# A change to a kernel

A Trainium2 kernel in raw Bass for eight cores. Each change is traced through the code before it is run; then its result is given, and at the end why.

## The inputs

From the reference program:

~~~python
D_MODEL = 1024
BATCH = 8
SEQ = 2048
DEPTH = 1
DEC_BATCH = 128
DEC_SEQ = 4
PAST_LEN = 16384
PAGE_SIZE = 128
N_META = 16
POOL_WINDOWS = (2, 4, 8, 16)
N_POOL_GROUPS = len(POOL_WINDOWS)
POOL_W = D_MODEL // 2
POOL_GC = POOL_W // N_POOL_GROUPS
POOL_BUF = max(POOL_WINDOWS) - 1
CONV_W = D_MODEL - POOL_W
CONV_HEADS = 4
CONV_K = 3
CONV_BUF = CONV_K - 1
MIX_W = POOL_W + CONV_W
IN_W = POOL_W + 3 * CONV_W
D_FF = 4 * D_MODEL
EPS = 1e-6
kernel_name = "hymba_pool_shortconv_decode_step"
def setup_inputs(seed: int = 0) -> dict:
    key = jax.random.key(seed)
    ks = jax.random.split(key, 16)
    f32 = jnp.float32
    n = lambda k, s, sc: jax.random.normal(k, s, f32) * sc
    return {
        "x_prompt": n(ks[0], (BATCH, SEQ, D_MODEL), 1.0),
        "x_sample": n(ks[1], (DEC_BATCH, DEC_SEQ, D_MODEL), 1.0),
        "state_pool": n(ks[2], (DEPTH, DEC_BATCH, POOL_BUF, POOL_W), 1.0),
        "state_conv": n(ks[3], (DEPTH, DEC_BATCH, CONV_BUF, CONV_W), 1.0),
        "meta_tokens": n(ks[4], (N_META, D_MODEL), 1.0),
        "norm1_g": 1.0 + n(ks[5], (DEPTH, D_MODEL), 0.05),
        "w_in": n(ks[6], (DEPTH, D_MODEL, IN_W), D_MODEL ** -0.5),
        "pool_w": n(ks[7], (DEPTH, N_POOL_GROUPS, POOL_GC, POOL_GC), POOL_GC ** -0.5),
        "pool_scale": 1.0 + n(ks[8], (DEPTH, POOL_W), 0.1),
        "conv_w": n(ks[9], (DEPTH, CONV_K, CONV_W), CONV_K ** -0.5),
        "w_out": n(ks[10], (DEPTH, MIX_W, D_MODEL), MIX_W ** -0.5),
        "norm2_g": 1.0 + n(ks[11], (DEPTH, D_MODEL), 0.05),
        "w1": n(ks[12], (DEPTH, D_MODEL, D_FF), D_MODEL ** -0.5),
        "w2": n(ks[13], (DEPTH, D_FF, D_MODEL), D_FF ** -0.5),
        "final_g": 1.0 + n(ks[14], (D_MODEL,), 0.05),
    }
~~~

## The kernel

This version passes the check below. Parts that the changes do not touch are left out, as marked.

~~~python
import contextlib
import numpy as np
import concourse.bass as bass
import concourse.mybir as mybir
from concourse.bass_utils import run_bass_kernel_spmd
F32 = mybir.dt.float32
BF16 = mybir.dt.bfloat16
U8 = mybir.dt.uint8
ALU = mybir.AluOpType
AF = mybir.ActivationFunctionType
N_CORES = 8
D = 1024
SEQ = 2048
NMETA = 16
NSEQ_S = 16
TS = 4
NS = NSEQ_S * TS
EPS = 1e-6
POOL_WIN = (2, 4, 8, 16)
PROMPT_COLS = (448, 464, 464, 448, 224)
NG = len(PROMPT_COLS)
LAST = NG - 1
SKIP = tuple(NMETA if g == 0 else 0 for g in range(NG))
CSKIP = tuple(NMETA - 2 if g == 0 else 0 for g in range(NG))
SCOLS = tuple(NS if g == LAST else 0 for g in range(NG))
M_OUT = tuple(PROMPT_COLS[g] + SCOLS[g] for g in range(NG))
N_IN = tuple(SKIP[g] + M_OUT[g] for g in range(NG))
NB = max(N_IN)
H = 16
UL = H + max(PROMPT_COLS)
NBLK = 4
NSTEP = NBLK * NG
TM = M_OUT[LAST] // 2
class Engine:
    def __init__(self, queue):
        self.queue = queue
        self.passed = {}
    def wait_ge(self, sem, count):
        if count > self.passed.get(id(sem), 0):
            self.queue.wait_ge(sem, count)
            self.passed[id(sem)] = count
def build_nc():
    nc = bass.Bass("TRN2", target_bir_lowering=False)
    def din(name, shape):
        return nc.dram_tensor(name, list(shape), F32, kind="ExternalInput").ap()
    def dout(name, shape):
        return nc.dram_tensor(name, list(shape), F32, kind="ExternalOutput").ap()
# ... lines 48 to 62 left out
    TOTAL = 212736
    big = nc.alloc_sbuf_tensor("big", [128, TOTAL], U8)
    cur = [0]
    def carve(nbytes, dt, pattern=None, at=None, **kw):
        if at is None:
            off = cur[0]
            cur[0] += (nbytes + 63) // 64 * 64
        else:
            off = at
        assert off + nbytes <= TOTAL, (off, nbytes)
        v = big[:, off:off + nbytes].bitcast(dt)
        if pattern:
            v = v.rearrange(pattern, **kw)
        return v
    X_OFF, X = [], []
# ... lines 78 to 84 left out
    CST = carve(40 * 4, F32)
# ... lines 86 to 90 left out
    PSC = carve(4 * 4, F32)
    ONES = carve(128 * 2, BF16)
    ONES32 = carve(128 * 4, F32)
    ZERO = carve(16 * 4, F32)
    WS = carve(4 * 4, F32)
    R0 = cur[0]
    WIN = [carve(8 * 512 * 2, BF16, "p (c k e) -> p c k e", c=4, k=8) for _ in range(4)]
    WOUT_OFF = cur[0]
    WOUT = carve(8 * 1024 * 2, BF16, "p (k e) -> p k e", k=8)
    R2 = cur[0]
    UB = carve(4 * UL * 4, F32, "p (c n) -> p c n", c=4)
    UBS_OFF = cur[0]
    UBS = carve(4 * 304 * 4, F32, "p (c n) -> p c n", c=4)
    ZB = carve(4 * UL * 4, F32, "p (c n) -> p c n", c=4)
    ZBS = carve(4 * 96 * 4, F32, "p (c n) -> p c n", c=4)
    PT = [carve(UL * 4, F32) for _ in range(2)]
    R2_END = cur[0]
    MD_OFF = cur[0]
    MD = [carve(8 * NB * 2, BF16, "p (k n) -> p k n", k=8) for _ in range(2)]
    CV_OFF = cur[0]
# ... lines 111 to 113 left out
    CVL = carve(4 * M_OUT[LAST] * 4, F32, "p (t n) -> p t n", t=4, at=CV_OFF)
    SQ = [carve(2 * NB * 4, F32, "p (t n) -> p t n", t=2) for _ in range(2)]
    ACC = carve(2 * NB * 4, F32, "p (t n) -> p t n", t=2)
    HI = carve(NB * 2, BF16)
    LO = carve(NB * 2, BF16)
    RS = carve(NB * 4, F32)
    PWF = carve(512 * 4, F32, "p (g c) -> p g c", g=4, at=H2_OFF[4])
    PWS = carve(512 * 2, BF16, "p (g c) -> p g c", g=4, at=H2_OFF[4] + 2048)
    CT = carve(4 * NB * 4, F32, "p (c n) -> p c n", c=4, at=H2_OFF[2])
    STG = [carve(4096, F32, "p (k n) -> p k n", k=2, at=o) for o in [X_OFF[2] + 4096 * j for j in range(3)] + [X_OFF[3] + 8192]]
    U1 = carve(4 * UL * 4, F32, "p (c n) -> p c n", c=4, at=X_OFF[3])
    assert 4 * NB * 4 <= 8 * N_IN[2] * 2 and 4 * UL * 4 <= 8192 <= 8 * N_IN[3] * 4 - 4096
    RSD = [[carve(NB * 4, F32, at=X_OFF[4] + (2 * g + j) * NB * 4) for j in range(2)] for g in range(2)]
# ... lines 127 to 131 left out
    RB = [carve(2 * NB * 4, F32, "p (t n) -> p t n", t=2, at=MD_OFF + 8 * NB * 2 + i * 2 * NB * 4) for i in range(2)]
    OUT = [carve(8 * TM * 4, F32, "p (k n) -> p k n", k=8, at=H2_OFF[i]) for i in range(2)]
    WIN0K = WIN[0].rearrange("p c k e -> p (c k e)").rearrange("p (k c e) -> p k c e", k=8, c=4)
    SQ4 = (SQ[0], SQ[1], ACC, CV0)
    psall = nc.alloc_psum_tensor("psall", [128, 4096], F32).ap()
    PSP = [psall[:, i * 1024:(i + 1) * 1024].rearrange("p (t n) -> p t n", t=2) for i in range(4)]
    def ubuf(g):
        return U1 if g == 1 else UB
    def cvbuf(g, p):
        return CVL[:, 2 * p:2 * p + 2, :] if g == LAST else (CV0, CV1)[p]
    def xcols(g, k0, k1):
        return X[g][:, k0:k1, SKIP[g]:]
    def four(kind, i):
        return [(kind, i, p) for p in range(4)]
    def two(kind, g):
        return [(kind, g, p) for p in range(2)]
    ROUND = (two("u", 0) + two("u", 1) + two("c", 0) + two("h", 0) + [("c", 1, 0), ("b", 0, 0), ("c", 1, 1), ("b", 0, 1)] + two("h", 1) + four("o", 0)
# ... lines 149 to 153 left out
    PLACE = {unit: i for i, unit in enumerate(ROUND)}
    def pair(kind, g, p):
        return PLACE[kind, g, p] % 3
    def norm_src(v, k0, k1):
        return X[v][:, k0:k1, :] if v < 5 else xcols(v % 5, k0, k1)
    def norm_n(v):
        return N_IN[v] if v < 5 else M_OUT[v % 5]
    def norm_dst(v, k):
        g = v % 5
        return H2[g][:, k:k + 1, :] if v < 5 else H2[g][:, k:k + 1, SKIP[g]:] if v < 10 else xcols(g, k, k + 1)
    def norm_gain(v):
        return (g1T, g2T, fgT)[v // 5]
    def chain(v):
        return 5 * (v - 2)
    def taps(g):
        return 4 * min(g, 2) + 3 * max(g - 2, 0)
    SQUARE_V = (0, 5, 70, 74, 76, 80)
    with contextlib.ExitStack() as st:
        def sem(name):
            return st.enter_context(nc.semaphore(name))
        cst_in, pwf_in, sp_in, sc_in = sem("cst_in"), sem("pwf_in"), sem("sp_in"), sem("sc_in")
        x_in = [[sem("x%d_%d_in" % (g, j)) for j in range(4)] if g < 2 else sem("x%d_in" % g) for g in range(NG)]
        win0_in = [sem("win0_%d_in" % j) for j in range(4)]
# ... lines 177 to 185 left out
        f_full, d_full, t_full, stat_full, fold_full = sem("f_full"), sem("d_full"), sem("t_full"), sem("stat_full"), sem("fold_full")
# ... lines 187 to 195 left out
        sq_done, sum_chain, hi_done, ln_done, rs_done, applied = sem("sq_done"), sem("sum_chain"), sem("hi_done"), sem("ln_done"), sem("rs_done"), sem("applied")
# ... lines 197 to 199 left out
        def emptied(kind, g, p):
            if kind == "u":
                return (u_out_v, 2 * g + p + 1) if g < 2 else (u_out_a, 2 * (g - 2) + p + 1) if g < LAST else (us_out, p + 1)
            if kind == "c":
                return (c_out_v, 2 * g + p + 1) if g < 2 else (c_out_a, 2 * (g - 2) + p + 1) if g < LAST else (cs_out, p + 1)
            if kind == "h":
                return z_done, 2 * g + p + 1
            if kind == "b":
                return y_done, 2 * g + p + 1
            return {"o": x_mixed, "f": relu_done, "d": x_added}[kind], 4 * g + p + 1
        def hidden(i):
            on_v = sum(v <= i for v in SQUARE_V)
            return (squared_v, on_v) if i in SQUARE_V else (squared_a, i + 1 - on_v)
        @block.sync
        def _(queue):
# ... lines 215 to 232 left out
            L = H + PROMPT_COLS[LAST]
# ... lines 234 to 241 left out
            def store(g, j):
                e.wait_ge(applied, 8 * (8 + g) + 2 * j + 2)
                queue.dma_start(out=yg[g][j], in_=xcols(g, 2 * j, 2 * j + 2)).then_inc(y_out, 16)
# ... lines 245 to 260 left out
        def _(queue):
            e = Engine(queue)
            def claim(kind, g, p):
                i = PLACE[kind, g, p]
                if i >= 3:
                    e.wait_ge(*emptied(*ROUND[i - 3]))
                return PSP[i % 3]
            def warm(n):
                for _ in range(n):
                    queue.matmul(out=PSP[2][:, 1, 0:128], lhsT=ONES, rhs=ONES, start=True, stop=True)
            def gained(g, k):
                if g == 0:
                    e.wait_ge(gained_v, k + 1)
                elif k in (1, 4, 6):
                    e.wait_ge(gained_v, 9 + (1, 4, 6).index(k))
                else:
                    e.wait_ge(gained_a, 1 + (0, 2, 3, 5, 7).index(k))
            def first_stat(j):
                e.wait_ge(first_sum, j + 1)
                ins = queue.matmul(out=PSP[3][:, 0, 0:N_IN[0]], lhsT=ONES32, rhs=SQ4[j][:, 0, 0:N_IN[0]], start=(j == 0), stop=(j == 3))
                if j == 3:
                    ins.then_inc(stat_full, 1)
            def u_step(g, j):
                if g == 0:
                    e.wait_ge(cast_v, j + 1)
                    e.wait_ge(cast_a, j + 1)
                for c in range(4):
                    ps = claim("u", g, c // 2) if j == 0 and c % 2 == 0 else PSP[pair("u", g, c // 2)]
                    for k in (2 * j, 2 * j + 1):
                        gained(g, k)
                        ins = queue.matmul(out=ps[:, c % 2, 0:N_IN[g]], lhsT=WIN0K[:, k, c, :], rhs=H2[g][:, k, :], start=(k == 0), stop=(k == 7))
                    if j == 3 and c % 2 == 1:
                        ins.then_inc(u_full, 1)
            def stat(v):
                n = norm_n(v)
                e.wait_ge(sum_chain, chain(v) + 5)
                if v < 4:
                    e.wait_ge(wout_folded, 4)
                else:
                    e.wait_ge(applied, 8 * (v - 4) + 8)
                queue.matmul(out=PSP[3][:, v % 2, 0:n], lhsT=ONES, rhs=HI[:, 0:n], start=True, stop=False)
                queue.matmul(out=PSP[3][:, v % 2, 0:n], lhsT=ONES, rhs=LO[:, 0:n], start=False, stop=True).then_inc(stat_full, 1)
            def fold(q):
                e.wait_ge(pws_set, q + 1)
                e.wait_ge(wout_in[0], 16)
                if q == 0:
                    e.wait_ge(rs_done, 4)
                else:
                    e.wait_ge(wout_folded, q)
                for t in range(2):
                    ins = queue.matmul(out=PSP[3][:, t, :], lhsT=PWS[:, q, :], rhs=WOUT[:, q, t * 512:(t + 1) * 512], start=True, stop=True)
                ins.then_inc(fold_full, 1)
# ... lines 313 to 377 left out
            def down(i, p):
                b, g = divmod(i, NG)
                n = M_OUT[g]
                ps = claim("d", i, p)
                for t in range(2):
                    d = 2 * p + t
                    for f in range(8):
                        e.wait_ge(w2_in[b % 2][f // 4], 16 * (b // 2 + 1))
                        e.wait_ge(*hidden(4 * i + f // 2))
                        ins = queue.matmul(out=ps[:, t, 0:n], lhsT=W2B[b % 2][:, f, d * 128:(d + 1) * 128], rhs=A2[i % 2][:, f, 0:n],
                                           start=(f == 0), stop=(f == 7))
                ins.then_inc(d_full, 1)
            def tail_up(half, p):
                lo, h = half * TM, p // 2
                ps = claim("f", NSTEP - 1 + half, p)
                for t in range(2):
                    f = 2 * (p % 2) + t
                    for k in range(8):
                        ins = queue.matmul(out=ps[:, t, 0:TM], lhsT=W1H[1][h][:, k, f * 128:(f + 1) * 128], rhs=H2[LAST][:, k, lo:lo + TM],
                                           start=(k == 0), stop=(k == 7))
                ins.then_inc(f_full, 1)
# ... lines 399 to 413 left out
            def tail_stat(half):
                out = PSP[2][:, half, 0:TM]
                parts = (CV0, SQ[0], SQ[1]) if half else (CV0, SQ[1])
                for i, part in enumerate(parts):
                    if half == 0:
                        e.wait_ge(t_sum, 2)
                        e.wait_ge(t_sq, 4)
                    else:
                        e.wait_ge(*((t_sum, 3), (t_sq, 7), (t_sq, 8))[i])
                    for t in range(2):
                        ins = queue.matmul(out=out, lhsT=ONES32, rhs=part[:, t, 0:TM], start=(i + t == 0), stop=(i == len(parts) - 1 and t == 1))
                ins.then_inc(stat_full, 1)
            e.wait_ge(ones_set, 1)
            warm(60)
# ... lines 428 to 436 left out
            queue.matmul(out=PSP[3][:, 1, 0:N_IN[1]], lhsT=ONES32, rhs=SQ4[0][:, 0, 0:N_IN[1]], start=True, stop=False)
            queue.matmul(out=PSP[3][:, 1, 0:N_IN[1]], lhsT=ONES32, rhs=SQ4[3][:, 0, 0:N_IN[1]], start=False, stop=True).then_inc(stat_full, 1)
            for p in range(2):
                in_proj("c", 0, p, c_full)
# ... lines 441 to 516 left out
        def add_squares(e, queue, v, j):
            n = norm_n(v)
            e.wait_ge(sum_chain, chain(v) + j - 1)
            e.wait_ge(sq_done, 4 * (v - 2) + SQ_AT[v][j])
            if j == 1:
                e.wait_ge(sq_done, 4 * (v - 2) + SQ_AT[v][0])
            queue.tensor_tensor(out=ACC[:, :, 0:n], in0=ACC[:, :, 0:n], in1=SQ[j % 2][:, :, 0:n], op=ALU.add).then_inc(sum_chain, 1)
        def fold_sum(e, queue, v):
            n = norm_n(v)
            e.wait_ge(sum_chain, chain(v) + 3)
            queue.tensor_tensor(out=ACC[:, 0, 0:n], in0=ACC[:, 0, 0:n], in1=ACC[:, 1, 0:n], op=ALU.add).then_inc(sum_chain, 1)
        def low_part(e, queue, v):
            n = norm_n(v)
            e.wait_ge(hi_done, v - 1)
            e.wait_ge(stat_full, v)
            queue.tensor_tensor(out=LO[:, 0:n], in0=ACC[:, 0, 0:n], in1=HI[:, 0:n], op=ALU.subtract).then_inc(sum_chain, 1)
        def conv_rms(e, queue, g, c):
            n = M_OUT[g]
            cv = cvbuf(g, c // 2)[:, c % 2, 0:n]
            e.wait_ge(tap[c], taps(g) + 3)
            e.wait_ge(rs_done, 2 * g + 1)
            queue.tensor_tensor(out=cv, in0=cv, in1=RSD[g][0][:, SKIP[g]:SKIP[g] + n], op=ALU.mult).then_inc(tap[c], 1)
        def pool0(e, queue, g):
            u, L = ubuf(g), H + PROMPT_COLS[g]
            u_there(e, g, 0)
            if g >= 2:
                e.wait_ge(o_full, 4 * (g - 2) + 4)
            queue.tensor_tensor(out=MD[g % 2][:, 0, 0:PROMPT_COLS[g]], in0=u[:, 0, H - 1:L - 1], in1=u[:, 0, H:L], op=ALU.subtract).then_inc(pool0_done, 1)
        def u_there(e, g, p):
            e.wait_ge(*(u_out_v, 2 * g + p + 1) if g < 2 else (u_out_a, 2 * (g - 2) + p + 1))
            if g:
                e.wait_ge(u_halo, 2 * (g - 1) + p + 1)
        SPOOL = (0, 1, 5, 10)
        def spool_add(e, queue, c, level):
            L, Hh, step = 304, 240, 16 << level
            lo = Hh - (POOL_WIN[c] - 2) * 16 + 16 * sum(2 << i for i in range(level))
            src = UBS[:, c, :] if level == 0 else PT[(level - 1) % 2]
            e.wait_ge(us_out, c // 2 + 1)
            e.wait_ge(sp_in, 16)
            e.wait_ge(spool, SPOOL[c] + level)
            if level < 2 and (level - c) % 2:
                e.wait_ge(pool_done, 12 + c)
            queue.tensor_tensor(out=PT[level % 2][:, lo:L], in0=src[:, lo:L], in1=src[:, lo - step:L - step], op=ALU.add).then_inc(spool, 1)
        SQ_AT = {v: {0: 1, 1: 2, 2: 3, 3: 4} for v in range(2, 14)}
        for v in (3, 4, 5, 6, 7):
# ... lines 562 to 576 left out
        def _(queue):
            e = Engine(queue)
            def gain(g, k):
                e.wait_ge(cst_in, 16)
                e.wait_ge(x_in[g][k // 2], 16)
                queue.tensor_scalar(out=H2[g][:, k:k + 1, :], in0=X[g][:, k:k + 1, :], scalar1=g1T[:, k:k + 1], scalar2=None, op0=ALU.mult).then_inc(gained_v, 1)
            def halves(g, j, sq, after=0):
                n = N_IN[g]
                t = SQ4[j]
                e.wait_ge(first_sq, sq)
                e.wait_ge(first_sum, after)
                queue.tensor_tensor(out=t[:, 0, 0:n], in0=t[:, 0, 0:n], in1=t[:, 1, 0:n], op=ALU.add).then_inc(first_sum, 1)
            def add_square(j, sq, after):
                n = N_IN[1]
                e.wait_ge(first_sq, sq)
                e.wait_ge(first_sum, after)
                queue.tensor_tensor(out=SQ4[0][:, :, 0:n], in0=SQ4[0][:, :, 0:n], in1=SQ4[j][:, :, 0:n], op=ALU.add).then_inc(first_sum, 1)
            def cast_win0(k):
                e.wait_ge(win0_in[k // 2], 16)
                queue.tensor_copy(out=WIN0K[:, k].rearrange("p c e -> p (c e)"), in_=STG[k // 2][:, k % 2, :]).then_inc(cast_v, 1)
            def scaled_out(g, p, dst, lo, hi, off, power, done):
                kind = "u" if done is u_out_v else "c"
                r = RSD[g][power - 1][:, lo:hi]
                e.wait_ge(rs_done, 2 * g + power)
                queue.tensor_tensor(out=dst, in0=PSP[pair(kind, g, p)][:, :, lo - off:hi - off], in1=r.unsqueeze(1).to_broadcast([128, 2, hi - lo]),
                                    op=ALU.mult).then_inc(done, 1)
            def u_out(g, p):
                lo, n = (0 if g == 0 else H), N_IN[g]
                e.wait_ge(u_full, 2 * g + p + 1)
                if g == 1:
                    e.wait_ge(cast_a, 4)
                scaled_out(g, p, ubuf(g)[:, 2 * p:2 * p + 2, lo:lo + n], 0, n, 0, 1, u_out_v)
            def c_out(g, p):
                n = N_IN[g]
                e.wait_ge(c_full, 2 * g + p + 1)
                if g == 0:
                    scaled_out(0, p, ZB[:, 2 * p:2 * p + 2, CSKIP[0]:n], CSKIP[0], n, CSKIP[0], 2, c_out_v)
                else:
                    scaled_out(1, p, CT[:, 2 * p:2 * p + 2, 0:n], 0, n, 0, 2, c_out_v)
            def z_out(g, p):
                c0, lo, n = 2 * p, (0 if g == 0 else H) + CSKIP[g], PROMPT_COLS[g] + SKIP[g] - CSKIP[g]
                ps = PSP[pair("h", g, p)]
                z = ZB[:, c0:c0 + 2, lo:lo + n]
                e.wait_ge(h_full, 2 * g + p + 1)
                e.wait_ge(*(c_out_v, 2 * g + p + 1) if g < 2 else (c_out_a, 2 * (g - 2) + p + 1))
                if g:
                    e.wait_ge(z_halo[c0], g)
                    e.wait_ge(z_halo[c0 + 1], g)
                y = CT[:, c0:c0 + 2, 0:n] if g == 1 else z
                ins = queue.tensor_tensor(out=z, in0=ps[:, :, 0:n], in1=y, op=ALU.mult)
                if SCOLS[g]:
                    zs = ZBS[:, c0:c0 + 2, 32:96]
                    e.wait_ge(cs_out, p + 1)
                    ins = queue.tensor_tensor(out=zs, in0=ps[:, :, n:n + NS], in1=zs, op=ALU.mult)
                ins.then_inc(z_done, 1)
            def scan0(c):
                w, i = POOL_WIN[c], c - 1
                e.wait_ge(zero_set, 1)
                e.wait_ge(u_out_v, c // 2 + 1)
                if i >= 2:
                    e.wait_ge(pool_done, i - 1)
                    e.wait_ge(ws_kept, i - 1)
                queue.tensor_tensor_scan(out=PT[i % 2][:, H - w:H], data0=UB[:, c, H - w:H], data1=ZERO[:, 0:w], initial=0.0,
                                         op0=ALU.add, op1=ALU.subtract).then_inc(scan0_done, 1)
            def scan(g, c):
                w, L, i = POOL_WIN[c], H + PROMPT_COLS[g], 3 * g + c - 1
                u = ubuf(g)[:, c, :]
                s = PT[i % 2]
                u_there(e, g, c // 2)
                if g == 0:
                    e.wait_ge(scan0_done, c)
                    first = s[:, H - 1:H]
                else:
                    e.wait_ge(ws_kept, i - 2)
                    if g < LAST or c == 1:
                        e.wait_ge(ws_kept, i - 1)
                    e.wait_ge(pool_done, i - 1)
                    first = WS[:, c:c + 1]
                if g == LAST and c > 1:
                    e.wait_ge(spool, SPOOL[c])
                queue.tensor_tensor_scan(out=s[:, H:L], data0=u[:, H:L], data1=u[:, H - w:L - w], initial=first, op0=ALU.add, op1=ALU.subtract).then_inc(scan_done, 1)
            def pool(g, c):
                w, L, i = POOL_WIN[c], H + PROMPT_COLS[g], 3 * g + c - 1
                e.wait_ge(scan_done, i + 1)
                if g >= 2:
                    e.wait_ge(o_full, 4 * (g - 2) + 4)
                queue.scalar_tensor_tensor(out=MD[g % 2][:, c, 0:L - H], in0=ubuf(g)[:, c, H:L], scalar=-float(w), in1=PT[i % 2][:, H:L],
                                           op0=ALU.mult, op1=ALU.add).then_inc(pool_done, 1)
            def spool0():
                e.wait_ge(us_out, 1)
                e.wait_ge(sp_in, 16)
                e.wait_ge(o_full, 12)
                queue.tensor_tensor(out=MD[0][:, 0, PROMPT_COLS[LAST]:M_OUT[LAST]], in0=UBS[:, 0, 224:288], in1=UBS[:, 0, 240:304], op=ALU.subtract).then_inc(spool, 1)
            def spool_end(c):
                levels = c + 1
                e.wait_ge(spool, SPOOL[c] + levels + 1)
                queue.tensor_tensor(out=MD[0][:, c, PROMPT_COLS[LAST]:M_OUT[LAST]], in0=PT[(levels - 1) % 2][:, 240:304], in1=PT[levels % 2][:, 240:304],
                                    op=ALU.add).then_inc(spool, 1)
            def conv_tap(g, c, j):
                n = PROMPT_COLS[g]
                cv = cvbuf(g, c // 2)[:, c % 2, 0:n]
                e.wait_ge(tap[c], taps(g) + j)
                queue.scalar_tensor_tensor(out=cv, in0=ZB[:, c, H - 2 + j:H - 2 + j + n], scalar=cw[:, j, c:c + 1], in1=cv, op0=ALU.mult, op1=ALU.add).then_inc(tap[c], 1)
            def conv_stap(c, j):
                n = PROMPT_COLS[LAST]
                cv = CVL[:, c, n:n + NS]
                e.wait_ge(stap[c], j)
                queue.scalar_tensor_tensor(out=cv, in0=ZBS[:, c, 16 * j:16 * j + NS], scalar=cw[:, j, c:c + 1], in1=cv, op0=ALU.mult, op1=ALU.add).then_inc(stap[c], 1)
            def y_out_pair(g, p):
                c0, n = 2 * p, M_OUT[g]
                e.wait_ge(b_full, 2 * g + p + 1)
                for c in (c0, c0 + 1):
                    e.wait_ge(tap[c], taps(g + 1))
                    if g == LAST:
                        e.wait_ge(stap[c], 3)
                if g >= 2:
                    e.wait_ge(o_full, 4 * (g - 2) + 4)
                queue.tensor_tensor(out=MD[g % 2][:, 4 + c0:6 + c0, 0:n], in0=PSP[pair("b", g, p)][:, :, 0:n], in1=cvbuf(g, p)[:, :, 0:n], op=ALU.mult).then_inc(y_done, 1)
            def add_mixed(g, p):
                x = xcols(g, 2 * p, 2 * p + 2)
                e.wait_ge(o_full, 4 * g + p + 1)
                queue.tensor_tensor(out=x, in0=PSP[pair("o", g, p)][:, :, 0:M_OUT[g]], in1=x, op=ALU.add).then_inc(x_mixed, 1)
            def add_mlp(i, p):
                g = i % NG
                x = xcols(g, 2 * p, 2 * p + 2)
                e.wait_ge(d_full, 4 * i + p + 1)
                queue.tensor_tensor(out=x, in0=PSP[pair("d", i, p)][:, :, 0:M_OUT[g]], in1=x, op=ALU.add).then_inc(x_added, 1)
# ... lines 704 to 716 left out
            def square(i, p, m, lo, n):
                e.wait_ge(relu_done, 4 * i + p + 1)
                free_a2(e, i, p)
                r = RB[p % 2][:, :, 0:n]
                queue.tensor_tensor(out=A2[m][:, 2 * p:2 * p + 2, lo:lo + n], in0=r, in1=r, op=ALU.mult).then_inc(squared_v, 1)
            def tail_add(half, p):
                i = 4 * half + p
                x = X[LAST][:, 2 * p:2 * p + 2, half * TM:half * TM + TM]
                e.wait_ge(t_full, i + 1)
                queue.tensor_tensor(out=x, in0=PSP[p % 2][:, :, 0:TM], in1=x, op=ALU.add).then_inc(t_added, 1)
            def tail_scale(half, j):
                y = OUT[half][:, 4 * j:4 * j + 4, :]
                e.wait_ge(t_rs, half + 1)
                e.wait_ge(t_gain_a, 8 + 4 if half else 4 * j + 4)
                if half and j:
                    e.wait_ge(t_gain_p, 4)
                queue.tensor_tensor(out=y, in0=y, in1=PSP[2][:, half, 0:TM].unsqueeze(1).to_broadcast([128, 4, TM]), op=ALU.mult).then_inc(t_scaled, 1)
            queue.memset(ONES, 1.0 / D).then_inc(ones_set, 1)
            queue.memset(ONES32, 1.0 / D).then_inc(ones32_set, 1)
            queue.memset(ZERO, 0.0).then_inc(zero_set, 1)
# ... lines 737 to 849 left out
            conv_tap(2, 2, 2)
            conv_tap(2, 3, 2)
            add_squares(e, queue, 5, 3)
            y_out_pair(2, 1)
            scan(3, 1)
            pool0(e, queue, 3)
            pool(3, 1)
            scan(3, 2)
            scan(3, 3)
            pool(3, 2)
            pool(3, 3)
            fold_sum(e, queue, 5)
            low_part(e, queue, 5)
            add_squares(e, queue, 6, 1)
            z_out(3, 0)
            add_squares(e, queue, 6, 2)
            conv_tap(3, 0, 1)
            z_out(3, 1)
            conv_tap(3, 0, 2)
            apply(5, 0)
            conv_tap(3, 2, 1)
# ... lines 871 to 879 left out
            for k in range(2, 5):
                apply(5, k)
            add_mixed(2, 1)
            for k in range(5, 8):
                apply(5, k)
            add_mixed(2, 2)
            add_squares(e, queue, 6, 3)
            fold_sum(e, queue, 6)
            add_mixed(2, 3)
            low_part(e, queue, 6)
            scan(4, 1)
            pool0(e, queue, 4)
            pool(4, 1)
            spool0()
            spool_add(e, queue, 1, 0)
            add_squares(e, queue, 7, 1)
            spool_add(e, queue, 1, 1)
            add_squares(e, queue, 7, 2)
            spool_end(1)
            apply(6, 0)
# ... lines 900 to 940 left out
            conv_stap(2, 2)
            conv_stap(3, 2)
            spool_add(e, queue, 3, 2)
            y_out_pair(4, 1)
            apply(7, 6)
            apply(7, 7)
            spool_add(e, queue, 3, 3)
            fold_sum(e, queue, 8)
            spool_end(3)
            square(0, 0, 0, 0, M_OUT[0])
            low_part(e, queue, 8)
            for k in range(2):
                apply(8, k)
            add_mixed(4, 0)
            for k in range(2, 5):
                apply(8, k)
            add_mixed(4, 1)
            apply(8, 5)
            apply(8, 6)
            add_mixed(4, 2)
            apply(8, 7)
            add_mixed(4, 3)
            add_squares(e, queue, 9, 2)
            add_squares(e, queue, 9, 3)
            fold_sum(e, queue, 9)
            low_part(e, queue, 9)
            square(1, 1, 1, 0, M_OUT[1])
            for k in range(8):
                apply(9, k)
            for i in range(NSTEP - 4):
                for p in range(4):
                    add_mlp(i, p)
                if i == 15:
                    fold_sum(e, queue, 10)
                    low_part(e, queue, 10)
                    square(17, 2, 1, 0, M_OUT[2])
            for k in range(6):
                apply(10, k)
            add_mlp(16, 0)
            apply(10, 6)
            apply(10, 7)
            for p in range(1, 4):
                add_mlp(16, p)
            fold_sum(e, queue, 11)
            low_part(e, queue, 11)
            square(18, 2, 0, 0, M_OUT[3])
            for k in range(7):
                apply(11, k)
            add_mlp(17, 0)
            apply(11, 7)
            for p in range(1, 4):
                add_mlp(17, p)
            add_mlp(18, 0)
            fold_sum(e, queue, 12)
            low_part(e, queue, 12)
            add_mlp(18, 1)
            add_squares(e, queue, 13, 1)
            add_mlp(18, 2)
            apply(12, 0)
            apply(12, 1)
            add_mlp(18, 3)
            add_squares(e, queue, 13, 2)
            square(19, 0, 1, 0, TM)
            add_squares(e, queue, 13, 3)
# ... lines 1005 to 1019 left out
            e.wait_ge(t_sq, 6)
            queue.tensor_tensor(out=CV0[:, :, 0:TM], in0=CV0[:, :, 0:TM], in1=SQ[1][:, :, 0:TM], op=ALU.add).then_inc(t_sum, 1)
            tail_add(1, 3)
            tail_scale(0, 1)
# ... lines 1024 to 1028 left out
        def _(queue):
            e = Engine(queue)
            def gain(g, k):
                e.wait_ge(cst_in, 16)
                e.wait_ge(x_in[g][k // 2], 16)
                queue.activation(out=H2[g][:, k:k + 1, :], in_=X[g][:, k:k + 1, :], func=AF.Copy, scale=g1T[:, k:k + 1]).then_inc(gained_a, 1)
            def square_piece(g, j):
                e.wait_ge(x_in[g][j], 16)
                if g:
                    e.wait_ge(stat_full, 1)
                queue.activation(out=SQ4[j][:, :, 0:N_IN[g]], in_=X[g][:, 2 * j:2 * j + 2, :], func=AF.Square).then_inc(first_sq, 1)
            def cast_win0(k):
                e.wait_ge(win0_in[k // 2], 16)
                queue.copy(out=WIN0K[:, k].rearrange("p c e -> p (c e)"), in_=STG[k // 2][:, k % 2, :]).then_inc(cast_a, 1)
            def log_rms(v):
                n = norm_n(v)
                e.wait_ge(stat_full, v + 1)
                e.wait_ge(rs_done, 2 * v if v < 2 else v + 2)
                queue.activation(out=RS[:, 0:n], in_=PSP[3][:, v % 2, 0:n], func=AF.Ln, bias=EPS).then_inc(ln_done, 1)
            def rms(v):
                n = norm_n(v)
                e.wait_ge(ln_done, v + 2)
                queue.activation(out=PSP[3][:, v % 2, 0:n], in_=RS[:, 0:n], func=AF.Exp, scale=-0.5).then_inc(rs_done, 1)
            def first_rms(g, power):
                n = N_IN[g]
                e.wait_ge(ln_done, g + 2)
                queue.activation(out=RSD[g][power - 1][:, 0:n], in_=RS[:, 0:n], func=AF.Exp, scale=-0.5 * power).then_inc(rs_done, 1)
            def sq(v, j):
                g, n = v % 5, norm_n(v)
                if v < 5:
                    e.wait_ge(x_in[v], 16)
                elif v < 10:
                    e.wait_ge(x_mixed, 4 * g + j + 1)
                else:
                    e.wait_ge(x_added, 4 * (15 + g) + j + 1)
                if v == 2 and j < 3:
                    e.wait_ge(stat_full, 2)
                elif j == 3:
                    e.wait_ge(sum_chain, chain(v) + 1)
                else:
                    e.wait_ge(sum_chain, chain(v - 1) + (5, 3, 2)[j])
                queue.activation(out=(ACC if j == 0 else SQ[j % 2])[:, :, 0:n], in_=norm_src(v, 2 * j, 2 * j + 2), func=AF.Square).then_inc(sq_done, 1)
            def high(v):
                n = norm_n(v)
                e.wait_ge(sum_chain, chain(v) + 4)
                e.wait_ge(stat_full, v)
                queue.copy(out=HI[:, 0:n], in_=ACC[:, 0, 0:n]).then_inc(hi_done, 1)
            def u_halo_copy(g, p):
                c0, L = 2 * p, H + PROMPT_COLS[g]
                e.wait_ge(*(u_out_v, 2 * g + p + 1) if g < 2 else (u_out_a, 2 * (g - 2) + p + 1))
                if g:
                    r = 0 if g == 1 else g
                    e.wait_ge(pool_done, 3 * r + 2 * p + 1)
                    if p == 0:
                        e.wait_ge(pool0_done, r + 1)
                queue.copy(out=ubuf(g + 1)[:, c0:c0 + 2, 0:H], in_=ubuf(g)[:, c0:c0 + 2, L - H:L]).then_inc(u_halo, 1)
            def keep_ws(g, c):
                L, i = H + PROMPT_COLS[g], 3 * g + c - 1
                e.wait_ge(scan_done, i + 1)
                queue.copy(out=WS[:, c:c + 1], in_=PT[i % 2][:, L - 1:L]).then_inc(ws_kept, 1)
            def tap0(g, c):
                p, n = c // 2, PROMPT_COLS[g]
                e.wait_ge(z_done, 2 * g + p + 1)
                if g == 0:
                    e.wait_ge(stat_full, 2)
                else:
                    e.wait_ge(z_halo[c], g)
                    e.wait_ge(y_done, 7 if g == LAST else 2 * (g - 1) + p + 1)
                queue.activation(out=cvbuf(g, p)[:, c % 2, 0:n], in_=ZB[:, c, H - 2:H - 2 + n], func=AF.Copy, scale=cw[:, 0, c:c + 1]).then_inc(tap[c], 1)
            def stap0(c):
                n = PROMPT_COLS[LAST]
                e.wait_ge(z_done, 9 + c // 2)
                e.wait_ge(sc_in, 16)
                queue.activation(out=CVL[:, c, n:n + NS], in_=ZBS[:, c, 0:NS], func=AF.Copy, scale=cw[:, 0, c:c + 1]).then_inc(stap[c], 1)
            def z_halo_copy(g, c):
                L = H + PROMPT_COLS[g]
                e.wait_ge(tap[c], taps(g) + 3)
                queue.copy(out=ZB[:, c, H - 2:H], in_=ZB[:, c, L - 2:L]).then_inc(z_halo[c], 1)
            def u_out(g, p):
                c0, n = 2 * p, PROMPT_COLS[g]
                ps = PSP[pair("u", g, p)]
                e.wait_ge(u_full, 2 * g + p + 1)
                r = 0 if g == 2 else g - 1
                e.wait_ge(pool_done, 3 * r + 2 * p + 1)
                if p == 0:
                    e.wait_ge(pool0_done, r + 1)
                e.wait_ge(u_halo, 2 * (g - 1) + p + 1)
                queue.copy(out=UB[:, c0:c0 + 2, H:H + n], in_=ps[:, :, 0:n]).then_inc(u_out_a, 1)
                if SCOLS[g]:
                    e.wait_ge(y_done, 8)
                    queue.copy(out=UBS[:, c0:c0 + 2, 240:304], in_=ps[:, :, n:n + NS]).then_inc(us_out, 1)
            def c_out(g, p):
                c0, n = 2 * p, PROMPT_COLS[g]
                ps = PSP[pair("c", g, p)]
                e.wait_ge(c_full, 2 * g + p + 1)
                e.wait_ge(z_halo[c0], g)
                e.wait_ge(z_halo[c0 + 1], g)
                queue.copy(out=ZB[:, c0:c0 + 2, H:H + n], in_=ps[:, :, 0:n]).then_inc(c_out_a, 1)
                if SCOLS[g]:
                    queue.copy(out=ZBS[:, c0:c0 + 2, 32:96], in_=ps[:, :, n:n + NS]).then_inc(cs_out, 1)
            def scale_pool_w(q):
                e.wait_ge(pwf_in, 16)
                e.wait_ge(psc_set, 4)
                queue.activation(out=PWS[:, q, :], in_=PWF[:, q, :], func=AF.Copy, scale=PSC[:, q:q + 1]).then_inc(pws_set, 1)
            def fold_out(q):
                e.wait_ge(fold_full, q + 1)
                queue.copy(out=WOUT[:, q, :].rearrange("p (t n) -> p t n", t=2), in_=PSP[3]).then_inc(wout_folded, 1)
            def spool_less(c):
                levels = c + 1
                e.wait_ge(spool, SPOOL[c] + levels)
                queue.activation(out=PT[levels % 2][:, 240:304], in_=UBS[:, c, 240:304], func=AF.Copy, scale=-float(POOL_WIN[c])).then_inc(spool, 1)
            def relu(i, p, n):
                e.wait_ge(f_full, 4 * i + p + 1)
                if i == 0:
                    e.wait_ge(o_full, 16)
                if 4 * i + p >= 2:
                    e.wait_ge(*hidden(4 * i + p - 2))
                queue.activation(out=RB[p % 2][:, :, 0:n], in_=PSP[pair("f", i, p)][:, :, 0:n], func=AF.Relu).then_inc(relu_done, 1)
            def square(i, p, m, lo, n):
                e.wait_ge(relu_done, 4 * i + p + 1)
                free_a2(e, i, p)
                queue.activation(out=A2[m][:, 2 * p:2 * p + 2, lo:lo + n], in_=RB[p % 2][:, :, 0:n], func=AF.Square).then_inc(squared_a, 1)
            def relu_square(i, p):
                n = M_OUT[i % NG]
                relu(i, p, n)
                square(i, p, i % 2, 0, n)
            def tail_square(half, p):
                i = 4 * half + p
                e.wait_ge(t_added, i + 1)
                if half and p == 0:
                    e.wait_ge(stat_full, 15)
                if half == 0 and p == 0:
                    e.wait_ge(y_done, 10)
                if half == 0 and p in (1, 2):
                    e.wait_ge(sum_chain, chain(13) + 3)
                if half == 0 and p == 3:
                    e.wait_ge(t_sum, 1)
# ... lines 1166 to 1169 left out
            def tail_gain(half, k):
                e.wait_ge(t_added, 4 * half + k // 2 + 1)
                queue.activation(out=OUT[half][:, k:k + 1, :], in_=X[LAST][:, k:k + 1, half * TM:half * TM + TM], func=AF.Copy, scale=fgT[:, k:k + 1]).then_inc(t_gain_a, 1)
            def tail_log(half):
                e.wait_ge(stat_full, 15 + half)
                e.wait_ge(*(t_rs, 1) if half else (rs_done, 16))
                queue.activation(out=RS[:, 0:TM], in_=PSP[2][:, half, 0:TM], func=AF.Ln, bias=EPS).then_inc(t_ln, 1)
            def tail_rms(half):
                e.wait_ge(t_ln, half + 1)
                queue.activation(out=PSP[2][:, half, 0:TM], in_=RS[:, 0:TM], func=AF.Exp, scale=-0.5).then_inc(t_rs, 1)
            queue.dma_start(out=CST, in_=cst_d).then_inc(cst_in, 16)
            e.wait_ge(ones32_set, 1)
# ... lines 1182 to 1276 left out
            u_out(3, 0)
            z_halo_copy(2, 3)
            sq(6, 1)
            u_out(3, 1)
            keep_ws(3, 1)
            u_halo_copy(3, 0)
            keep_ws(3, 2)
            c_out(3, 0)
            keep_ws(3, 3)
            u_halo_copy(3, 1)
            high(5)
            c_out(3, 1)
            sq(6, 0)
            sq(6, 3)
            log_rms(5)
            tap0(3, 0)
            rms(5)
            tap0(3, 2)
            tap0(3, 3)
            tap0(3, 1)
            z_halo_copy(3, 0)
            z_halo_copy(3, 1)
            z_halo_copy(3, 2)
            z_halo_copy(3, 3)
            sq(7, 2)
            sq(7, 1)
            high(6)
            u_out(4, 0)
            sq(7, 0)
            u_out(4, 1)
            log_rms(6)
            rms(6)
            spool_less(1)
            c_out(4, 0)
            sq(7, 3)
            c_out(4, 1)
            tap0(4, 0)
            high(7)
            spool_less(2)
            tap0(4, 1)
            stap0(0)
            stap0(1)
            sq(8, 0)
            log_rms(7)
            rms(7)
            sq(8, 1)
            sq(8, 2)
            sq(8, 3)
            tap0(4, 2)
            tap0(4, 3)
            stap0(2)
            stap0(3)
            relu(0, 0, M_OUT[0])
            spool_less(3)
            relu(0, 1, M_OUT[0])
            high(8)
            square(0, 1, 0, 0, M_OUT[0])
            relu_square(0, 2)
            log_rms(8)
            rms(8)
            relu_square(0, 3)
            for j in range(4):
                sq(9, j)
            high(9)
            relu_square(1, 0)
            relu(1, 1, M_OUT[1])
            log_rms(9)
            rms(9)
            relu_square(1, 2)
            relu_square(1, 3)
            for i in range(2, NSTEP - 3):
                for p in range(4):
                    relu_square(i, p)
            for j in range(4):
                sq(10, j)
            relu_square(17, 0)
            high(10)
            relu_square(17, 1)
            log_rms(10)
            relu(17, 2, M_OUT[2])
            rms(10)
            relu_square(17, 3)
            for j in range(4):
                sq(11, j)
            relu_square(18, 0)
            high(11)
            relu_square(18, 1)
            relu(18, 2, M_OUT[3])
            log_rms(11)
            rms(11)
            relu_square(18, 3)
            for j in range(4):
                sq(12, j)
            high(12)
            sq(13, 0)
            sq(13, 1)
            log_rms(12)
            rms(12)
            sq(13, 2)
            relu(19, 0, TM)
            sq(13, 3)
            relu(19, 1, TM)
            square(19, 1, 1, 0, TM)
# ... lines 1380 to 1413 left out
        def _(queue):
# ... lines 1415 to 1426 left out
            def load_w1(b, h):
                if b == 0:
                    e.wait_ge(*((u_full, 10), (c_full, 10))[h])
                elif b == 1:
                    e.wait_ge(*((h_full, 10), (b_full, 10))[h])
                else:
                    e.wait_ge(f_full, 4 * (NG * (b - 2) + LAST) + 2 * h + 2)
                queue.dma_start(out=W1H[b % 2][h], in_=w1_d[2 * b + h]).then_inc(w1_in[b % 2][h], 16)
# ... lines 1435 to 1448 left out
            def tail_sum(p):
                e.wait_ge(t_sq, p + 1)
                e.wait_ge(t_sum, p - 1)
                queue.tensor_tensor(out=CV0[:, :, 0:TM], in0=CV0[:, :, 0:TM], in1=SQ[p % 2][:, :, 0:TM], op=ALU.add).then_inc(t_sum, 1)
            def tail_gain(k):
                e.wait_ge(t_added, 4 + k // 2 + 1)
                queue.tensor_scalar(out=OUT[1][:, k:k + 1, :], in0=X[LAST][:, k:k + 1, TM:2 * TM], scalar1=fgT[:, k:k + 1], scalar2=None, op0=ALU.mult).then_inc(t_gain_p, 1)
# ... lines 1456 to 1463 left out
            low_part(e, queue, 3)
            add_squares(e, queue, 4, 1)
            add_squares(e, queue, 4, 2)
            fold_sum(e, queue, 4)
            low_part(e, queue, 4)
            load_w1(0, 0)
            load_w1(0, 1)
            add_squares(e, queue, 7, 3)
            fold_sum(e, queue, 7)
            low_part(e, queue, 7)
            add_squares(e, queue, 8, 1)
            spool_add(e, queue, 3, 0)
            add_squares(e, queue, 8, 2)
            spool_add(e, queue, 3, 1)
            add_squares(e, queue, 8, 3)
            load_w2(0)
            load_w1(1, 0)
            load_w1(1, 1)
            add_squares(e, queue, 9, 1)
# ... lines 1483 to 1498 left out
def kernel(x_prompt, x_sample, state_pool, state_conv, meta_tokens, norm1_g, w_in, pool_w, pool_scale, conv_w,
# ... lines 1500 to 1503 left out
    def feat(a):
        k = a.shape[-1] // 128
        return np.ascontiguousarray(a.reshape(-1, k, 128).transpose(2, 1, 0))
# ... lines 1507 to 1532 left out
    R = res.results
    def rows(a):
        return np.asarray(a).transpose(2, 1, 0).reshape(a.shape[2], -1)
# ... lines 1536 to 1553 left out
~~~

## The check

Each version is built for the chip and then run in the instruction-level simulator with its race detector on. The run must end, and the outputs must be finite and agree with the reference within bounds. A version can fail by a data race, a semaphore race, a deadlock, NaN or inf, wrong values, a read of memory that it has not written, or a refusal by the build. The simulator fills memory that was never written with NaN and refuses most reads of bytes that still belong to an earlier tile.

## Change 1, to the kernel above

~~~diff
--- before.py
+++ after.py
@@ -163,8 +163,9 @@
         return H2[g][:, k:k + 1, :] if v < 5 else H2[g][:, k:k + 1, SKIP[g]:] if v < 10 else xcols(g, k, k + 1)
     def norm_gain(v):
         return (g1T, g2T, fgT)[v // 5]
+    STACKED = range(5, 13)
     def chain(v):
-        return 5 * (v - 2)
+        return 5 * (v - 2) + 2 * sum(w < v for w in STACKED)
     def taps(g):
         return 4 * min(g, 2) + 3 * max(g - 2, 0)
     SQUARE_V = (0, 5, 70, 74, 76, 80)
@@ -293,11 +294,14 @@
                         ins.then_inc(u_full, 1)
             def stat(v):
                 n = norm_n(v)
-                e.wait_ge(sum_chain, chain(v) + 5)
+                e.wait_ge(sum_chain, chain(v + 1))
                 if v < 4:
                     e.wait_ge(wout_folded, 4)
                 else:
                     e.wait_ge(applied, 8 * (v - 4) + 8)
+                if v in STACKED:
+                    queue.matmul(out=PSP[3][:, v % 2, 0:n], lhsT=ONES, rhs=HI[:, 0:n], start=True, stop=True).then_inc(stat_full, 1)
+                    return
                 queue.matmul(out=PSP[3][:, v % 2, 0:n], lhsT=ONES, rhs=HI[:, 0:n], start=True, stop=False)
                 queue.matmul(out=PSP[3][:, v % 2, 0:n], lhsT=ONES, rhs=LO[:, 0:n], start=False, stop=True).then_inc(stat_full, 1)
             def fold(q):
@@ -525,10 +529,17 @@
             n = norm_n(v)
             e.wait_ge(sum_chain, chain(v) + 3)
             queue.tensor_tensor(out=ACC[:, 0, 0:n], in0=ACC[:, 0, 0:n], in1=ACC[:, 1, 0:n], op=ALU.add).then_inc(sum_chain, 1)
+        def fold_halves(e, queue, v):
+            n = norm_n(v)
+            e.wait_ge(sum_chain, chain(v) + 5)
+            queue.tensor_tensor(out=ACC[0:64, 0, 0:n], in0=ACC[0:64, 0, 0:n], in1=ACC[0:64, 1, 0:n], op=ALU.add).then_inc(sum_chain, 1)
         def low_part(e, queue, v):
             n = norm_n(v)
             e.wait_ge(hi_done, v - 1)
             e.wait_ge(stat_full, v)
+            if v in STACKED:
+                queue.tensor_tensor(out=HI[64:128, 0:n], in0=ACC[0:64, 0, 0:n], in1=HI[0:64, 0:n], op=ALU.subtract).then_inc(sum_chain, 1)
+                return
             queue.tensor_tensor(out=LO[:, 0:n], in0=ACC[:, 0, 0:n], in1=HI[:, 0:n], op=ALU.subtract).then_inc(sum_chain, 1)
         def conv_rms(e, queue, g, c):
             n = M_OUT[g]
@@ -856,9 +867,10 @@
             pool(3, 1)
             scan(3, 2)
             scan(3, 3)
+            fold_sum(e, queue, 5)
             pool(3, 2)
+            fold_halves(e, queue, 5)
             pool(3, 3)
-            fold_sum(e, queue, 5)
             low_part(e, queue, 5)
             add_squares(e, queue, 6, 1)
             z_out(3, 0)
@@ -886,8 +898,9 @@
             add_squares(e, queue, 6, 3)
             fold_sum(e, queue, 6)
             add_mixed(2, 3)
+            fold_halves(e, queue, 6)
+            scan(4, 1)
             low_part(e, queue, 6)
-            scan(4, 1)
             pool0(e, queue, 4)
             pool(4, 1)
             spool0()
@@ -947,6 +960,7 @@
             spool_add(e, queue, 3, 3)
             fold_sum(e, queue, 8)
             spool_end(3)
+            fold_halves(e, queue, 8)
             square(0, 0, 0, 0, M_OUT[0])
             low_part(e, queue, 8)
             for k in range(2):
@@ -963,6 +977,7 @@
             add_squares(e, queue, 9, 2)
             add_squares(e, queue, 9, 3)
             fold_sum(e, queue, 9)
+            fold_halves(e, queue, 9)
             low_part(e, queue, 9)
             square(1, 1, 1, 0, M_OUT[1])
             for k in range(8):
@@ -972,6 +987,7 @@
                     add_mlp(i, p)
                 if i == 15:
                     fold_sum(e, queue, 10)
+                    fold_halves(e, queue, 10)
                     low_part(e, queue, 10)
                     square(17, 2, 1, 0, M_OUT[2])
             for k in range(6):
@@ -982,6 +998,7 @@
             for p in range(1, 4):
                 add_mlp(16, p)
             fold_sum(e, queue, 11)
+            fold_halves(e, queue, 11)
             low_part(e, queue, 11)
             square(18, 2, 0, 0, M_OUT[3])
             for k in range(7):
@@ -992,6 +1009,7 @@
                 add_mlp(17, p)
             add_mlp(18, 0)
             fold_sum(e, queue, 12)
+            fold_halves(e, queue, 12)
             low_part(e, queue, 12)
             add_mlp(18, 1)
             add_squares(e, queue, 13, 1)
@@ -1066,10 +1084,19 @@
                 elif j == 3:
                     e.wait_ge(sum_chain, chain(v) + 1)
                 else:
-                    e.wait_ge(sum_chain, chain(v - 1) + (5, 3, 2)[j])
+                    e.wait_ge(sum_chain, chain(v - 1) + (chain(v) - chain(v - 1), 3, 2)[j])
                 queue.activation(out=(ACC if j == 0 else SQ[j % 2])[:, :, 0:n], in_=norm_src(v, 2 * j, 2 * j + 2), func=AF.Square).then_inc(sq_done, 1)
+            def lift(v):
+                n = norm_n(v)
+                e.wait_ge(sum_chain, chain(v) + 4)
+                queue.copy(out=ACC[0:64, 1, 0:n], in_=ACC[64:128, 0, 0:n]).then_inc(sum_chain, 1)
             def high(v):
                 n = norm_n(v)
+                if v in STACKED:
+                    e.wait_ge(sum_chain, chain(v) + 6)
+                    e.wait_ge(stat_full, v)
+                    queue.copy(out=HI[0:64, 0:n], in_=ACC[0:64, 0, 0:n]).then_inc(hi_done, 1)
+                    return
                 e.wait_ge(sum_chain, chain(v) + 4)
                 e.wait_ge(stat_full, v)
                 queue.copy(out=HI[:, 0:n], in_=ACC[:, 0, 0:n]).then_inc(hi_done, 1)
@@ -1284,6 +1311,7 @@
             c_out(3, 0)
             keep_ws(3, 3)
             u_halo_copy(3, 1)
+            lift(5)
             high(5)
             c_out(3, 1)
             sq(6, 0)
@@ -1300,6 +1328,7 @@
             z_halo_copy(3, 3)
             sq(7, 2)
             sq(7, 1)
+            lift(6)
             high(6)
             u_out(4, 0)
             sq(7, 0)
@@ -1311,6 +1340,7 @@
             sq(7, 3)
             c_out(4, 1)
             tap0(4, 0)
+            lift(7)
             high(7)
             spool_less(2)
             tap0(4, 1)
@@ -1329,6 +1359,7 @@
             relu(0, 0, M_OUT[0])
             spool_less(3)
             relu(0, 1, M_OUT[0])
+            lift(8)
             high(8)
             square(0, 1, 0, 0, M_OUT[0])
             relu_square(0, 2)
@@ -1337,6 +1368,7 @@
             relu_square(0, 3)
             for j in range(4):
                 sq(9, j)
+            lift(9)
             high(9)
             relu_square(1, 0)
             relu(1, 1, M_OUT[1])
@@ -1350,6 +1382,7 @@
             for j in range(4):
                 sq(10, j)
             relu_square(17, 0)
+            lift(10)
             high(10)
             relu_square(17, 1)
             log_rms(10)
@@ -1359,6 +1392,7 @@
             for j in range(4):
                 sq(11, j)
             relu_square(18, 0)
+            lift(11)
             high(11)
             relu_square(18, 1)
             relu(18, 2, M_OUT[3])
@@ -1367,6 +1401,7 @@
             relu_square(18, 3)
             for j in range(4):
                 sq(12, j)
+            lift(12)
             high(12)
             sq(13, 0)
             sq(13, 1)
@@ -1470,6 +1505,7 @@
             load_w1(0, 1)
             add_squares(e, queue, 7, 3)
             fold_sum(e, queue, 7)
+            fold_halves(e, queue, 7)
             low_part(e, queue, 7)
             add_squares(e, queue, 8, 1)
             spool_add(e, queue, 3, 0)
~~~

### Trace

1. Hunks in diff order.
   - `STACKED = range(5, 13)`; `chain(v)` grows by 2 per stacked v below it (semaphore `sum_chain`).
   - `stat`: waits `chain(v + 1)`; stacked v use one matmul of `HI` into `PSP[3][:, v % 2]`.
   - New `fold_halves` (`ACC[0:64, 0]` += `ACC[0:64, 1]`); stacked `low_part` writes `HI[64:128]`.
   - Vector queue, v=5: `fold_sum` moves before `pool(3, 2)`, `fold_halves` goes between `pool(3, 2)` and `pool(3, 3)`.
   - Vector queue, v=6: `fold_halves` added, `scan(4, 1)` moves before `low_part`.
   - Vector queue, v=8 to 12: `fold_halves` added.
   - Scalar queue: `sq` j=0 count changes; new `lift`; `high` has a stacked form; `lift(5..12)` placed before each `high`.
   - Pool queue, v=7: `fold_halves` added.

2. Counts on `sum_chain`. For v=5, `chain(5)` = 15 + 0 = 15. Three `add_squares` take it to 18 and `fold_sum` (waits 18) to 19. `lift` waits 19 and gives 20, `fold_halves` waits 20 and gives 21, `high` waits 21, `low_part` gives 22. `chain(6)` = 20 + 2 = 22, which agrees. For v=12, `chain(12)` = 50 + 14 = 64 and `chain(13)` = 55 + 16 = 71, a difference of 7. v=13 is not stacked: `chain(14)` = 60 + 16 = 76 = 71 + 5, as `stat(13)` needs. For v=4, `chain(5)` = 10 + 5. The counts are consistent everywhere.

3. Does one matmul still give the full sum? `ONES` holds 1/D on all 128 partitions. After `fold_halves`, `ACC[0:64, 0]` holds each pair of partitions summed. `HI[0:64]` is its bf16 head and `HI[64:128]` the remainder, so the contraction adds head and remainder over 64 pairs. The arithmetic is sound.

4. Are overwrites of `HI` and `ACC` guarded? Both `high` and `low_part` wait `stat_full, v`, meaning stat v−1 has read `HI`. `low_part` also waits `hi_done, v - 1`, and `high` waits for `fold_halves`. `lift` writes `ACC[0:64, 1]` after `fold_sum` has finished reading it at +4. `sq(v, 0)` now waits `chain(v - 1) + (chain(v) - chain(v - 1))` = `chain(v)`, after the last reader of `ACC`. Ordered.

5. Operand legality. `lift` reads partitions 64–127 and writes 0–63; `low_part` reads 0–63 twice and writes 64–127. Both SBUF inputs of the vector forms start in quadrant 0, so the different-quadrant hazard that the Trainium skill's page "VectorE: DVE Perf Modes" describes for two tensor inputs is not met. For the Pool form at v=7 the output belongs to other cores' partitions; the Trainium skill does not say whether that instruction may shift partitions. This stays a lesser doubt.

6. Does the moved v=5 group still make progress? The vector queue now issues `scan(3, 3)`, `fold_sum(5)`, `pool(3, 2)`, `fold_halves(5)`, `pool(3, 3)`, `low_part(5)`. Waits are placed on the queue, so a blocked one holds everything behind it; the Trainium skill's PSUM page calls the VectorE and ScalarE queues strict FIFO.

7. `fold_halves(5)` waits `sum_chain` ≥ `chain(5) + 5` = 20. Value 20 comes only from `lift(5)`, on the scalar queue: the preceding chain ends at 19, and later increments in the chain depend on this one.

8. The scalar queue, in printed order: `keep_ws(3, 1)`, `u_halo_copy(3, 0)`, `keep_ws(3, 2)`, `c_out(3, 0)`, `keep_ws(3, 3)`, `u_halo_copy(3, 1)`, `lift(5)`, `high(5)`. What does `u_halo_copy(3, 1)` wait for? Its code is `r = 0 if g == 1 else g` and `e.wait_ge(pool_done, 3 * r + 2 * p + 1)`. With g=3, p=1: r=3 and the count is 9 + 2 + 1 = 12.

9. Which instruction brings `pool_done` to 12? `pool(g, c)` has i = 3g + c − 1 and increments once. `pool(3, 1)` is i=9, giving 10; `pool(3, 2)` gives 11; `pool(3, 3)` is i=11, giving 12. The numbering is confirmed by `spool_add`, which waits `pool_done, 12 + c` for the g=4 pools. So 12 needs `pool(3, 3)`.

10. Could `Engine.wait_ge` drop that wait? It drops only counts already passed; `u_halo_copy(3, 0)` passed 10, and no earlier scalar wait can have passed 12, since it would need `pool(3, 3)` as well. Could another queue run `pool(3, 3)`? `pool` is defined and called on the vector queue, where it stands after `fold_halves(5)`.

11. The cycle: `fold_halves(5)` waits for `lift(5)`; `lift(5)` is behind `u_halo_copy(3, 1)`, which waits for `pool(3, 3)`; `pool(3, 3)` is behind `fold_halves(5)`. Before the change both pools preceded `fold_sum(5)`, so the cycle did not exist. No timing avoids it. The wait in `u_halo_copy` is real: the halo copy overwrites the head of `UB`, which the g=3 pools share.

12. Remaining places. v=6: `fold_halves(6)` needs `lift(6)`, which follows `sq(7, 2)` and `sq(7, 1)`; these need adds of v=6 that are already issued, and `x_mixed` counts 11 and 10 (of group 2), supplied by `add_mixed(2, 2)` and `add_mixed(2, 1)`. The moved `scan(4, 1)` waits for `u_out(4, 0)`, behind `high(6)`, which needs only `fold_halves(6)`. Whether the TensorE queue puts group 4's u projection ahead of `stat(6)` lies in omitted lines. For v=8 `fold_halves(8)` follows `spool_end(3)`, and `lift(8)` follows `spool_less(3)` and `relu(0, 1)`; `spool_less(3)` needs only the level adds issued earlier, and `relu(0, 1)` waits on `f_full` and `o_full`, not on a vector instruction behind `fold_halves(8)` in the printed lines. For v=9 to 12 `lift` sits directly where `high` sat, and `fold_halves` directly before `low_part`, so nothing new is put between them.

13. Weighing. Counts, arithmetic and overwrites close; the Pool partition shift at v=7 and the unseen TensorE order at v=6 remain open but come later. The vector and scalar queues block each other at v=5 on every schedule. The forecast is that the simulation stops with instructions waiting for ever: a deadlock.

Verdict before the run: it deadlocks (chance of passing: 3 in 100).

### Result

The version deadlocked.

~~~text
DeadlockException: Deadlock detected!
simulate(): machine quiescent with 5 timeline(s) still parked — deadlock:
  Core 0: PL waits for PE, PE waits for PL.
  Core 0: PL is stuck at I-6215 (EventSemaphore, just before kernel.py:1469): u_full (Sem156) is 8 and must be >= 10. PE I-1084 (Matmult, kernel.py:331) would add 1, but comes 145 instructions after I-939, where PE is stuck; 1 more instruction would add to it.
  Core 0: PE is stuck at I-939 (EventSemaphore, just before kernel.py:303): sum_chain (Sem201) is 19 and must be >= 22. PL I-6221 (TensorTensor, kernel.py:527) would add 1, but comes 6 instructions after I-6215, where PL is stuck; 56 more instructions would add to it.
  Core 0: ACT is stuck at I-5458 (EventSemaphore, just before kernel.py:1111): pool_done (Sem184) is 11 and must be >= 12. DVE I-4698 (TensorScalarPtr, kernel.py:674) would add 1, but comes 3 instructions after I-4695, where DVE is stuck; 3 more instructions would add to it.
  Core 0: DVE is stuck at I-4695 (EventSemaphore, just before kernel.py:535): sum_chain (Sem201) is 19 and must be >= 20. PL I-6221 (TensorTensor, kernel.py:527) would add 1, but comes 6 instructions after I-6215, where PL is stuck; 56 more instructions would add to it.
  Core 0: SP is stuck at I-62 (EventSemaphore, just before kernel.py:232): y_done (Sem173) is 6 and must be >= 8. DVE I-4737 (TensorTensor, kernel.py:705) would add 1, but comes 42 instructions after I-4695, where DVE is stuck; 3 more instructions would add to it.
~~~

## Why change 1 failed

Another version passed the same check. Against the failing version:

~~~diff
--- before.py
+++ after.py
@@ -1310,8 +1310,8 @@
             keep_ws(3, 2)
             c_out(3, 0)
             keep_ws(3, 3)
+            lift(5)
             u_halo_copy(3, 1)
-            lift(5)
             high(5)
             c_out(3, 1)
             sq(6, 0)
~~~

The vector and scalar queues block each other over v=5. The change puts `fold_halves(e, queue, 5)` before `pool(3, 3)` on the vector queue. `fold_halves` waits `chain(v) + 5` = 20, and with `sum_chain` at 19 after `fold_sum(5)`, only `lift(5)` can supply that count: every other later increment depends on it.

On the scalar queue `lift(5)` stands behind `u_halo_copy(3, 1)`, which waits `pool_done` ≥ 3·3 + 2·1 + 1 = 12. The twelfth increment is `pool(3, 3)` (i = 9 + 3 − 1 = 11), behind `fold_halves(5)`.

The message shows both ends: ACT at `pool_done` 11 of 12, DVE at `sum_chain` 19 of 20. Its headline pair, PL and PE, is downstream: PE needs 22, PL needs `u_full` 10 from PE. For the DVE wait the message names a later Pool add as the next adder; by the code the missing one is `lift(5)`.

The repair issues `lift(5)` before `u_halo_copy(3, 1)`. It then needs only `fold_sum(5)`, so it raises 20, `fold_halves` runs, `pool(3, 3)` follows and the copy proceeds. This is a cure. Before the change both pools preceded `fold_sum(5)`, so no cycle existed. A chip would hang too: the waits are in the program, and the skill's hang guide lists unsatisfiable semaphore waits as a cause.

The trace in hindsight. The forecast was right. Steps 7 to 11 decided it: count 20 only from `lift(5)`, 12 only from `pool(3, 3)`, and the two queue orders that cross. The message confirms 19 and 11. Two details are off and change nothing in the forecast. Step 11 says the g=3 pools share the head that the halo copy overwrites, but `pool(3, 2)` and `pool(3, 3)` read only columns from `H` on; the head is read by `scan(3, 2)` and `scan(3, 3)`, which `pool_done` 12 implies. Step 12 says `high(6)` needs only `fold_halves(6)`, but it also waits `stat_full, v`, the `stat(5)` that step 4 names. The near version's pass settles step 12's open TensorE order at v=6 as free of deadlock in the simulator, and step 5's Pool partition shift as accepted by build and simulator; its behaviour on a chip is not run. Step 12 rested on left-out lines for the TensorE order.

To carry over. When a change adds a handoff from one in-order queue to another and back, check every wait that stands before the new instruction on the other queue: none may need an instruction issued after the new wait on the first.
